# A change to a kernel

A Trainium2 kernel in raw Bass. Each change is traced through the code before it is run; then its result is given, and at the end why.

## The inputs

From the reference program:

~~~python
D_MODEL = 1024
BATCH = 1
SEQ = 128
DEPTH = 1
DEC_BATCH = 1
DEC_SEQ = 512
PAST_LEN = 128
GRID_W = 64
POS_BASE = 10000.0
LN_EPS = 1e-5
A_W = D_MODEL // 2
A_HEADS = 4
A_DH = A_W // A_HEADS
N_DIR = 2
CHUNK = 64
B_W = D_MODEL // 4
B_GROUPS = 4
B_GW = B_W // B_GROUPS
C_W = D_MODEL // 4
POOL_WINDOWS = (2, 4, 8, 16)
C_GROUPS = len(POOL_WINDOWS)
C_GW = C_W // C_GROUPS
N_BRANCH = 3
_SEG = (A_W, A_W, A_W, A_W, N_DIR * 2 * A_HEADS, B_W, C_W, N_BRANCH * D_MODEL)
IN_SPLITS = tuple(int(s) for s in np.cumsum(_SEG)[:-1])
W_IN_COLS = int(sum(_SEG))
N_GROUPS = 4
EXP_PER_GROUP = 4
N_EXPERTS = N_GROUPS * EXP_PER_GROUP
TOP_K_INNER = 2
D_EXPERT = D_MODEL // 2
DEEPNORM_ALPHA = (2 * DEPTH) ** 0.25
DEEPNORM_BETA = (8 * DEPTH) ** -0.25
kernel_name = "hybrid_mlstm_fourier_pool_hmoe_diffusion_step"
F32 = jnp.float32
~~~

The reference program's inputs, by name, type and shape:

~~~text
x_prompt: float32 [1, 128, 1024]
x_sample: float32 [1, 512, 1024]
c: float32 [1, 1024]
state_C: float32 [1, 1, 2, 4, 128, 128]
state_n: float32 [1, 1, 2, 4, 128]
state_m: float32 [1, 1, 2, 4]
c_ctx: float32 [1024]
ln_in_g: float32 [1024]
ln_in_b: float32 [1024]
w_mod: float32 [1, 1024, 6144]
b_mod: float32 [1, 6144]
w_in: float32 [1, 1024, 5648]
b_if: float32 [1, 2, 2, 4]
ln_a_g: float32 [1, 512]
w_pa: float32 [1, 512, 1024]
w_pb: float32 [1, 256, 1024]
w_pc: float32 [1, 256, 1024]
w_pool: float32 [1, 4, 64, 64]
pool_scale: float32 [1, 256]
w_out: float32 [1, 1024, 1024]
ln1_g: float32 [1, 1024]
ln1_b: float32 [1, 1024]
w_r1: float32 [1, 1024, 4]
b_r1: float32 [1, 4]
w_r2: float32 [1, 1024, 4, 4]
b_r2: float32 [1, 4, 4]
w_up: float32 [1, 16, 1024, 1024]
w_down: float32 [1, 16, 512, 1024]
ln2_g: float32 [1, 1024]
ln2_b: float32 [1, 1024]
~~~

## The kernel

This version passes the check below. Parts that the changes do not touch are left out, as marked.

~~~python
from contextlib import ExitStack
import numpy as np
import concourse.bass as bass
from concourse import mybir
F32 = mybir.dt.float32
F32R = mybir.dt.float32r
I32 = mybir.dt.int32
ALU = mybir.AluOpType
ACT = mybir.ActivationFunctionType
AX = mybir.AxisListType
P = 128
D = 1024
KD = D // P
T_CTX, T_LAT = 128, 512
T = T_CTX + T_LAT
NT = T // P
GRID_W = 64
POS_BASE = 10000.0
H, DH, NDIR = 4, 128, 2
HE = DH + 1
A_W, B_W, C_W = D // 2, D // 4, D // 4
GW = 64
WINDOWS = (2, 4, 8, 16)
COL_Q, COL_K, COL_V, COL_O = 0, A_W, 2 * A_W, 3 * A_W
COL_IF = 4 * A_W
COL_FP = COL_IF + NDIR * 2 * H
COL_G = COL_FP + B_W + C_W
NG, EPG = 4, 4
NE = NG * EPG
FE = D // 2
KF = FE // P
ALPHA = 2.0 ** 0.25
EPS = 1e-5
NEG = -1.0e30
BW = 512
ROWS = 36
MAXT = NE + (2 * T - NE) // P
PIECE = 1024
RING = 4
SLOT = KD * 512
PADW = 8 + T_CTX + 16 + T_LAT + 8
SEG = ((0, T_CTX, 8), (T_CTX, T_LAT, 8 + T_CTX + 16))
# ... lines 43 to 49 left out
    ch = np.arange(GW)
# ... lines 51 to 54 left out
    def positions(n):
        t = np.arange(n)
        a = 2 * np.pi * ((t[:, None] * t[None, :]) % n) / n
        return np.cos(a) / n ** 0.5, np.sin(a) / n ** 0.5
# ... lines 59 to 69 left out
    at, where = 0, {}
# ... lines 71 to 92 left out
    def fill(name, group):
        fills[name] = (group, used.get(group, 0))
        used[group] = used.get(group, 0) + 1
# ... lines 96 to 156 left out
UNITS = [(0, 0), (0, 1)] + [(j, d) for i in range(4) for d, j in ((0, 1 + i), (1, 4 - i))]
FIRST_VISIT = [not any(UNITS[v][0] == UNITS[u][0] for v in range(u)) for u in range(len(UNITS))]
STEPS = [(b, n, j) for b in (1, 2, 0) for n in range(2) for j in range(NT)]
def backbone(nc, where, x_prompt, x_sample, c, state_C, state_n, state_m, c_ctx, ln_in_g, ln_in_b, w_mod, b_mod, w_in,
# ... lines 161 to 163 left out
    x_spill = nc.dram_tensor("x_spill", (T, D), F32).ap()
    u2_rows = nc.dram_tensor("u2_rows", (T, D), F32).ap()
    mod_rows = nc.dram_tensor("mod_rows", (2, 6 * D), F32).ap()
    y_slots = nc.dram_tensor("y_slots", (MAXT * P, D), F32).ap()
    w_in0, w_mod0 = w_in[0], w_mod[0]
    def ktiles(w, c0, n):
        return w[:, c0:c0 + n].rearrange("(k p) n -> p k n", p=P)
    def gate(b, n):
        return ktiles(w_in0, COL_G + b * D + 512 * n, 512)
    def krows(w):
        return w[0].rearrange("(k p) n -> p k n", p=P)
# ... lines 175 to 183 left out
    for i, (name, src, _) in enumerate(mixer):
# ... lines 185 to 190 left out
    with ExitStack() as ctx:
        region_at = {}
        def sb(name, shape, dt=F32):
            region_at[name] = -(-nc.sbuf_base // 32) * 32
            return ctx.enter_context(nc.sbuf_tensor(name, shape, dt))
        def rounded(name, region, at, n):
            return nc.alloc_sbuf_tensor_at(name, [P, n], F32R, offset=region_at[region] + 4 * at)[:, :]
        def sem(name):
            return ctx.enter_context(nc.semaphore(name))
        ps = ctx.enter_context(nc.psum_tensor("ps", [P, 8, BW], F32))
# ... lines 201 to 216 left out
        UL = 2 * H * T + NT * H * HE
# ... lines 218 to 224 left out
        def k_columns(hi, lo):
            h = hi.rearrange("p (k t) -> p k t", k=KD)
            l = [x.rearrange("p (k t) -> p k t", k=4) for x in lo]
            return lambda k: (h[:, k], l[k // 4][:, k % 4])
        uT_parts = k_columns(uT_hi_t, uT_lo_t)
        mT_parts = k_columns(mT_hi_t, mT_lo_t)
        def const(name):
            a, n = where[name]
            return consts[:, a:a + n]
        ident = const("ident")
        smallat = [0]
        def cols(n):
            a = smallat[0]
            smallat[0] += n
            return small[:, a:a + n]
# ... lines 240 to 273 left out
        xgT = [rounded("xgT_hi", "R_m", D, D), rounded("xgT_lo", "R_u", SLOT, D)]
        y_sb = R_m[:, 2 * D:3 * D]
        sig_h = R_m[:, 3 * D:3 * D + FE]
        hid = R_m[:, 3 * D + FE:4 * D]
        hidT = [rounded("hidT_hi", "R_m", 4 * D, FE), rounded("hidT_lo", "R_m", 4 * D + FE, FE)]
        stage_up = [ring[:, SLOT + q * PIECE:SLOT + (q + 1) * PIECE] for q in range(4)]
        stage_down = [r[:, a:a + PIECE] for r in (R_p, R_h) for a in (0, PIECE)]
        w_hi_lo = [(rounded("wa_hi", "ring", 2 * SLOT, SLOT), rounded("wa_lo", "ring", 3 * SLOT, SLOT)),
                   (rounded("wb_hi", "ring", 0, SLOT), rounded("wb_lo", "R_d", 0, SLOT)),
                   (rounded("wd_hi", "R_d", SLOT, SLOT), rounded("wd_lo", "R_u", 0, SLOT))]
        rt_at = [0]
        def rt(*shape):
            n = int(np.prod(shape))
            a = rt_at[0]
            rt_at[0] += n
            assert rt_at[0] <= NT * A_W
            v = R_h[:, a:a + n]
            if len(shape) == 2:
                v = v.rearrange("p (a b) -> p a b", a=shape[0])
            if len(shape) == 3:
                v = v.rearrange("p (a b c) -> p a b c", a=shape[0], b=shape[1])
            return v
# ... lines 296 to 301 left out
        before = rt(NT + 1, NE)
        count, n_tiles, tile_end, tile_base = (rt(NE) for _ in range(4))
# ... lines 304 to 331 left out
        tile_idx = sb("tile_idx", [P, MAXT], I32)
        idx_now = sb("idx_now", [P, 1], I32)
        slot_idx = sb("slot_idx", [P, 2 * NT], I32)
        plan = sb("plan", [1, MAXT + 2], I32)
        numer_flat = numer[:, :, :].rearrange("p h d -> p (h d)")
        hst = head_stats[:, 0:120].rearrange("p (n s) -> p n s", n=20)
        hmv = head_stats[:, 120:160].rearrange("p (n s) -> p n s", n=20)
# ... lines 339 to 345 left out
        S = {n: sem(n) for n in (
# ... lines 347 to 352 left out
            "r_std", "r_var", "route_exp", "route_neg", "route_sel", "rows1_loaded",
            "rows2_loaded", "sig_done", "silu_done", "silu_ready", "state_loaded", "states_stored",
            "std_ready", "u2_ready", "u2_stored0", "u2_stored1", "unit_done", "up_full", "var_ready",
            "vec_loaded", "hi_done", "split_done", "w_hi_done", "w_split", "w_hi_free", "uT_ready", "wg_split", "mT_hi_ready", "proj_loaded", "hidT_lo_ready", "xgT_lo_ready", "wg_loaded", "wpool_loaded",
            "wr_loaded", "x1_pre", "x1_ready", "x_back", "x_loaded", "x_loaded1", "x_ready", "x_spilled", "xgT_full",
            "xgT_ready", "xn_ready", "y_ready", "y_stored", "ya_ready", "zeros_stored")}
        pair_loaded = [sem(f"pair_loaded_{j}") for j in range(NT)]
        piece_loaded = [sem(f"piece_loaded_{q}") for q in range(8)]
        block = ctx.enter_context(nc.Block())
        def begin(pe, name):
            g, u = fills[name]
            if u:
                pe.wait_ge(free[g], u)
        def filled(ins, name):
            ins.then_inc(full[fills[name][0]], 1)
        def take(eng, name):
            g, u = fills[name]
            eng.wait_ge(full[g], u + 1)
        def release(ins, name):
            ins.then_inc(free[fills[name][0]], 1)
        def was_read(eng, name):
            g, u = fills[name]
            eng.wait_ge(free[g], u + 1)
        class Counted:
            def __init__(self, eng, name):
                self.eng, self.sem, self.n = eng, S[name], 0
            def __call__(self, ins, wait=True):
                self.n += 1
                ins.then_inc(self.sem, 1)
                if wait:
                    self.eng.wait_ge(self.sem, self.n)
        def bank(b):
            return ps[:, b, :]
        def gbank(name):
            return int(fills[name][0][1])
        def weights(name, k=KD):
            a = loads[name][0]
            return ring[:, a * SLOT:(a + 1) * SLOT].rearrange("p (k n) -> p k n", k=k)
        def loaded(eng, name):
            slot, n = loads[name]
            eng.wait_ge(slot_loaded[slot], 16 * (n + 1))
        def split_weights(name):
            return w_hi[1 if name == ("out", 1) else 0], w_lo[loads[name][0]]
        next_chunk = {4: ("gate", 1, 1), 9: ("gate", 2, 0), 14: ("gate", 2, 1), 19: "o", 24: ("gate", 0, 1), 29: ("out", 0)}
        HALF = T // 2
        def half_cols(s):
            return slice(s * HALF, (s + 1) * HALF)
        def tok(j):
            return slice(j * P, (j + 1) * P)
        def stage(i, q):
            return stage_down[q] if i == 2 else stage_up[q]
        def piece_sem(i, q):
            return piece_loaded[4 + q] if i == 2 else piece_loaded[q]
        def seg(s):
            return slice(SEG[s][0], SEG[s][0] + SEG[s][1])
        @block.sync
        def _(sp):
            sp.dma_start(consts[:], consts_d).then_inc(S["consts_loaded"], 16)
            r = 0
            for v, n in ((c_ctx.rearrange("(k p) -> k p", p=P), 8), (c.rearrange("b (k p) -> (b k) p", p=P), 8),
                         (ln_a_g.rearrange("b (k p) -> (b k) p", p=P), 4), (pool_scale.rearrange("b (k p) -> (b k) p", p=P), 2)):
                sp.dma_start(vec_in[r:r + n, :], v).then_inc(S["vec_loaded"], 16)
                r += n
            for n, (name, src, slot, former) in enumerate(chunks):
                if name in projections:
                    w, nk, last = projections[name]
                    take(sp, last)
                    for k in range(nk):
                        sp.dma_start(proj_rows[k], w[0, k * P:(k + 1) * P, :]).then_inc(S["proj_loaded"], 16)
                if former is not None:
                    take(sp, former)
                if n == 1:
                    sp.dma_start(mod_sb, b_mod[0].partition_broadcast(2)).then_inc(S["bmod_loaded"], 16)
                if n == 2:
                    sp.dma_start(x_tok[:, 0], x_prompt[0]).then_inc(S["x_loaded"], 16)
                if n == 3:
                    sp.dma_start(x_tok[:, 1:NT], x_sample[0].rearrange("(j p) d -> p j d", p=P)).then_inc(S["x_loaded1"], 16)
                if n == 4:
                    sp.dma_start(pos_t, pos_d.rearrange("(j p) d -> p j d", p=P)).then_inc(S["pos_loaded"], 16)
                    sp.dma_start(g_in, ln_in_g.partition_broadcast(P)).then_inc(S["gb_loaded"], 16)
                    sp.dma_start(b_in, ln_in_b.partition_broadcast(P)).then_inc(S["gb_loaded"], 16)
                sp.dma_start(weights(name), src).then_inc(slot_loaded[slot], 16)
            def load_tile(e, s):
                up = w_up[0, bass.ds(e, 1)].rearrange("e (k p) n -> p (e k) n", p=P)
                down = w_down[0, bass.ds(e, 1)].rearrange("e (k p) n -> p (e k) n", p=P)
                for i in range(3):
                    for q in range(4):
                        src = down[:, q:q + 1, :] if i == 2 else up[:, 2 * q:2 * q + 2, i * FE:(i + 1) * FE]
                        if i == 1:
                            sp.wait_ge(S["split_done"], 12 * s + q + 1)
                        elif not isinstance(s, int):
                            sp.wait_ge(S["split_done"], 12 * s + q - 7 if i == 0 else 12 * s + q - 3)
                        elif i == 2 and q == 0:
                            take(sp, "lg")
                        elif i == 2 and q == 2:
                            take(sp, "slots")
                            sp.wait_ge(S["plan_ready"], 1)
                        sp.dma_start(stage(i, q).rearrange("p (k n) -> p k n", k=src.shape[1]), src).then_inc(piece_sem(i, q), 16)
            take(sp, ("out", NT - 1))
            load_tile(0, 0)
            total = sp.value_load(plan[0:1, MAXT:MAXT + 1], min_val=NE, max_val=MAXT)
            with sp.Fori(1, total) as s:
                e = sp.value_load(plan[0:1, bass.ds(s, 1)], min_val=0, max_val=NE - 1)
                load_tile(e, s)
        @block.gpsimd
        def _(pool):
            chain = Counted(pool, "pool_chain")
            cleared = Counted(pool, "cleared")
            cleared(nc.gpsimd.memset(R_h[:, 0:KD * 2 * ROWS], 0.0), wait=False)
            cleared(nc.gpsimd.memset(w_pool_sb, 0.0), wait=False)
            cleared(nc.gpsimd.memset(gate_bias[0:ROWS, :], 0.0), wait=False)
            cleared(nc.gpsimd.memset(decays[:], 0.0), wait=False)
            cleared(nc.gpsimd.memset(m0[0:ROWS, :], 0.0), wait=True)
            with nc.allow_non_contiguous_dma(reason="16 gate columns"):
                for d in range(NDIR):
                    for s in range(2):
                        c0 = COL_IF + d * 2 * H + s * H
                        pool.dma_start(w_gates[:, :, s * ROWS + 32 * d:s * ROWS + 32 * d + H],
                                       ktiles(w_in0, c0, H)).then_inc(S["wg_loaded"], 16)
                        pool.dma_start(gate_bias[32 * d:32 * d + H, s:s + 1],
                                       b_if[0, d, s].rearrange("(h a) -> h a", a=1)).then_inc(S["m0_loaded"], 16)
                    pool.dma_start(m0[32 * d:32 * d + H, :],
                                   state_m[0, 0, d].rearrange("(h a) -> h a", a=1)).then_inc(S["m0_loaded"], 16)
                for g in range(4):
                    o = 64 * (g % 2)
                    pool.dma_start(w_pool_sb[o:o + 64, g // 2, o:o + 64], w_pool[0, g]).then_inc(S["wpool_loaded"], 16)
                for d in range(NDIR):
                    pool.dma_start(C_lat[:, d, :, 0:DH], state_C[0, 0, d].rearrange("h d e -> d h e")).then_inc(S["state_loaded"], 16)
# ... lines 481 to 498 left out
            W = PADW
# ... lines 500 to 522 left out
            def gather(s):
                nc.gpsimd.tensor_copy(idx_now[:], tile_idx[:, bass.ds(s, 1)] if not isinstance(s, int)
                                      else tile_idx[:, s:s + 1]).then_inc(S["idx_col"], 1)
                pool.wait_ge(S["idx_col"], s + 1)
                nc.gpsimd.tensor_tensor(pool_scratch, const("one"), const("one"), ALU.add)
                nc.gpsimd.indirect_dma_start(out=xg, out_offset=None, in_=u2_rows,
                                             in_offset=bass.IndirectOffsetOnAxis(ap=idx_now[:, 0:1], axis=0)
                                             ).then_inc(S["gathered"], 16)
# ... lines 531 to 548 left out
        def _(act):
# ... lines 550 to 561 left out
            def round_chunk(name):
                m = split_no[name]
                loaded(act, name)
                for q in range(4):
                    if name == ("out", 1):
                        take(act, ("Y", 29))
                    elif m:
                        act.wait_ge(S["w_hi_free"], 4 * (m - 1) + q + 1)
                    nc.scalar.copy(split_weights(name)[0][:, 2 * q:2 * q + 2], weights(name)[:, 2 * q:2 * q + 2]
                                   ).then_inc(S["w_hi_done"], 1)
# ... lines 572 to 633 left out
            def merge_gate(s):
                if s in next_chunk:
                    round_chunk(next_chunk[s])
                take(act, ("G", s))
                if s >= 2:
                    was_read(act, ("Y", s - 2))
                release(nc.scalar.activation(gate_sb[:, s % 2], bank(0), ACT.Sigmoid), ("G", s))
# ... lines 641 to 687 left out
            for d in range(KD):
                for s in (1, 0):
                    name = ("mT", d, s)
                    take(act, name)
                    nc.scalar.copy(mT_parts(d)[0][:, seg(s)], bank(gbank(name))[:, 0:SEG[s][1]]).then_inc(S["mT_hi_ready"], 1)
            round_chunk(("out", 1))
            row_src = {"g1": ln1_g[0], "b1": ln1_b[0]}
# ... lines 695 to 698 left out
                row_src[f"gate2_{cnd}"] = mod_rows[cnd, 5 * D:6 * D]
            for n, dst in ROW1.items():
                act.dma_start(dst, row_src[n].partition_broadcast(P)).then_inc(S["rows1_loaded"], 16)
            def round_weights(s, i):
                if not isinstance(s, int):
                    if i < 2:
                        act.wait_ge(S["up_full"], 2 * s + i - 1)
                    else:
                        act.wait_ge(S["down_full"], 2 * s)
                for q in range(4):
                    act.wait_ge(piece_sem(i, q), 16 * s + 16 if i == 2 else 32 * s + 16 * (i + 1))
                    nc.scalar.copy(w_hi_lo[i][0][:, q * PIECE:(q + 1) * PIECE], stage(i, q)).then_inc(S["hi_done"], 1)
            for j in range(NT):
                act.wait_ge(S["r_var"], j + 1)
                nc.scalar.activation(rstd[:, j:j + 1], rstd[:, j:j + 1], ACT.Sqrt).then_inc(S["r_std"], 1)
                for k in range(2):
                    name = ("uT2", j, k)
                    take(act, name)
                    release(nc.scalar.copy(u2T[:, j % 2, 4 * k:4 * k + 4].rearrange("p k t -> p (k t)"), bank(2 + k)), name)
            def round_rows(s):
                act.wait_ge(S["xgT_full"], s + 1)
                nc.scalar.copy(xgT[0].rearrange("p (b n) -> p b n", b=2), ps[:, 4:6, :]).then_inc(S["xgT_ready"], 1)
            act.wait_ge(S["route_neg"], 1)
            nc.scalar.activation(route_a, route_a, ACT.Exp).then_inc(S["route_exp"], 1)
            act.wait_ge(S["route_sel"], 1)
            nc.scalar.activation(route_b, route_b, ACT.Exp).then_inc(S["fine_exp"], 1)
            for n, dst in ROW2.items():
                src = {"g2": ln2_g[0], "b2": ln2_b[0]}.get(n)
                act.dma_start(dst, (row_src[n] if src is None else src).partition_broadcast(P)).then_inc(S["rows2_loaded"], 16)
            round_weights(0, 0)
            round_weights(0, 1)
            round_rows(0)
            round_weights(0, 2)
            def expert_tile(s, last):
                act.wait_ge(S["up_full"], 2 * s + 1)
                nc.scalar.activation(sig_h, bank(0), ACT.Sigmoid).then_inc(S["sig_done"], 1)
                if not last:
                    round_weights(s + 1, 0)
                    round_rows(s + 1)
                act.wait_ge(S["hT_full"], s + 1)
                nc.scalar.copy(hidT[0], bank(6)).then_inc(S["hidT_ready"], 1)
                if not last:
                    round_weights(s + 1, 1)
                act.wait_ge(S["down_full"], 2 * s + 1)
                act.wait_ge(S["y_stored"], 16 * s + 1)
                nc.scalar.copy(y_sb[:, 0:BW], bank(2)).then_inc(S["y_ready"], 1)
                act.wait_ge(S["down_full"], 2 * s + 2)
                nc.scalar.copy(y_sb[:, BW:D], bank(3)).then_inc(S["y_ready"], 1)
                act.wait_ge(S["y_ready"], 2 * s + 2)
                act.dma_start(y_slots[bass.ds(s * P, P), :], y_sb).then_inc(S["y_stored"], 16)
                if not last:
                    round_weights(s + 1, 2)
            act.wait_ge(S["plan_ready"], 1)
            total = act.value_load(plan[0:1, MAXT:MAXT + 1], min_val=NE, max_val=MAXT)
            last = act.value_load(plan[0:1, MAXT + 1:MAXT + 2], min_val=NE - 1, max_val=MAXT - 1)
            with act.Fori(0, last) as s:
                expert_tile(s, False)
            expert_tile(last, True)
            act.wait_ge(S["y_stored"], total * 16 + 1)
            nc.scalar.copy(scratch1[0:1, 3:4], const("one")[0:1, :]).then_inc(S["experts_done"], 1)
            def scale_first(j):
                act.wait_ge(pair_loaded[j], 32)
                yp = y_pair[j][:, 0]
                nc.scalar.activation(yp, yp, ACT.Copy, scale=w12[:, 0, j:j + 1]).then_inc(S["y1_scaled"], 1)
# ... lines 763 to 780 left out
        def _(dve):
            ch = Counted(dve, "dve_chain")
            tt, ts, stt = nc.vector.tensor_tensor, nc.vector.tensor_scalar, nc.vector.scalar_tensor_tensor
            def norm_stats(src, jj):
                ch(nc.vector.bn_stats(stats[:, 0:6], src[:, 0:BW]), wait=False)
                ch(nc.vector.bn_stats(stats[:, 6:12], src[:, BW:D]))
                ch(nc.vector.bn_aggr(mv[:, 2 * jj:2 * jj + 2], stats))
# ... lines 788 to 795 left out
            def mod(c_):
                take(dve, ("mod", c_))
                release(tt(mod_sb[:, c_ * BW:(c_ + 1) * BW], ps[0:2, c_ % 2, :], mod_sb[:, c_ * BW:(c_ + 1) * BW], ALU.add),
                        ("mod", c_))
            def in_stats(j):
                if j:
                    ch(tt(x_tok[:, j], x_tok[:, j], pos_t[:, j - 1], ALU.add))
                norm_stats(x_tok[:, j], j)
            def normalise(j):
                ch(ts(x_tok[:, j], x_tok[:, j], mv[:, 2 * j:2 * j + 1], rstd[:, j:j + 1], ALU.subtract, ALU.mult))
                tt(x_tok[:, j], x_tok[:, j], g_in, ALU.mult).then_inc(S["xn_ready"], 1)
# ... lines 807 to 860 left out
            def split_chunk(name):
                m = split_no[name]
                hi, lo = split_weights(name)
                for q in range(4):
                    dve.wait_ge(S["w_hi_done"], 4 * m + q + 1)
                    at = slice(2 * q, 2 * q + 2)
                    tt(lo[:, at], weights(name)[:, at], hi[:, at].bitcast(F32), ALU.subtract).then_inc(S["w_split"], 1)
# ... lines 868 to 881 left out
            def scans(out, initial_lat, initial_ctx, data0, data1, op0):
                for lo, hi, step in ((0, ROWS, 1), (32, ROWS, -1)):
                    for s in range(2):
                        n = SEG[s][1]
                        d0 = data0[lo:hi, 0:1].to_broadcast([hi - lo, n]) if data0 is one else data0[lo:hi, seg(s)][:, ::step]
                        init = (initial_lat if s else initial_ctx)
                        init = init if isinstance(init, float) else init[lo:hi, :]
                        ch(nc.vector.tensor_tensor_scan(out[lo:hi, seg(s)][:, ::step], d0, data1[lo:hi, seg(s)][:, ::step],
                                                        init, op0, ALU.add if op0 == ALU.mult else ALU.max))
# ... lines 891 to 894 left out
            M = rows[4]
# ... lines 896 to 907 left out
            def per_tile(a):
                return a[0:ROWS, :].rearrange("p (j a) -> p j a", a=1).to_broadcast([ROWS, NT, P])
# ... lines 910 to 919 left out
            def merge_step(s):
                b, n, j = STEPS[s]
                dst = merged[:, j, n * BW:(n + 1) * BW]
                take(dve, ("Y", s))
                was_read(dve, ("G", s))
                release(tt(dst if b == 1 else gated, gate_sb[:, s % 2], bank(1), ALU.mult), ("Y", s))
                was_read(dve, ("Y", s))
                if s == len(STEPS) - 1:
                    tt(dst, dst, gated, ALU.add).then_inc(S["merged_ready"], 1)
                elif b != 1:
                    ch(tt(dst, dst, gated, ALU.add))
# ... lines 931 to 1019 left out
            for j in range(NT):
# ... lines 1021 to 1030 left out
                norm_stats(rj, j)
                ts(rstd[:, j:j + 1], mv[:, 2 * j + 1:2 * j + 2], EPS, None, ALU.add).then_inc(S["r_var"], 1)
                dve.wait_ge(S["r_std"], j + 1)
                ch(nc.vector.reciprocal(rstd[:, j:j + 1], rstd[:, j:j + 1]))
                ts(rj, rj, mv[:, 2 * j:2 * j + 1], rstd[:, j:j + 1], ALU.subtract, ALU.mult).then_inc(S["x1_pre"], 1)
                dve.wait_ge(S["x1_pre"], j + 1)
                if j == 1:
# ... lines 1038 to 1040 left out
                    take(dve, ("uT2", j - 2, 1))
                ch(tt(u2[:, j % 2], rj, ROW1[f"scale2_{c_}"], ALU.mult))
                tt(u2[:, j % 2], u2[:, j % 2], ROW1[f"shift2_{c_}"], ALU.add).then_inc(S["u2_ready"], 1)
            def remainder(s, i, pieces):
                for q in pieces:
                    dve.wait_ge(S["hi_done"], 12 * s + 4 * i + q + 1)
                    at = slice(q * PIECE, (q + 1) * PIECE)
                    tt(w_hi_lo[i][1][:, at], stage(i, q), w_hi_lo[i][0][:, at].bitcast(F32), ALU.subtract).then_inc(S["split_done"], 1)
            dve.wait_ge(S["wr_loaded"], 16 * 4)
            dve.wait_ge(S["x1_ready"], NT)
            take(dve, "lg")
# ... lines 1052 to 1056 left out
            def col(a, n=NG):
                return a.rearrange("p (j a) -> p j a", a=1).to_broadcast([P, NT, n])
            pri = const("pri").rearrange("p (a n) -> p a n", a=1).to_broadcast([P, NT, NG])
            def first_max(values, mx, onehot):
                ch(nc.vector.tensor_reduce(mx, values, AX.X, ALU.max))
                ch(tt(onehot, values, col(mx), ALU.is_equal))
                ch(tt(onehot, onehot, pri, ALU.mult))
                ch(nc.vector.tensor_reduce(mtmp, onehot, AX.X, ALU.max))
                ch(tt(onehot, onehot, col(mtmp), ALU.is_equal))
            first_max(lc, m1, g_hot)
            tt(route_a3, lc, col(m1), ALU.subtract).then_inc(S["route_neg"], 1)
            dve.wait_ge(S["route_exp"], 1)
            ch(nc.vector.tensor_reduce(g_val, route_a3, AX.X, ALU.add))
# ... lines 1070 to 1115 left out
            for n_ in range(2 * NT):
                ch(ts(hot_place[:, n_], const("iota"), mr[:, n_:n_ + 1], None, ALU.is_equal), wait=False)
                i = ts(hot_tile[:, n_], const("tiles")[:, 0:MAXT], mt[:, n_:n_ + 1], const("tok")[:, n_ % NT:n_ % NT + 1],
                       ALU.is_equal, ALU.mult)
# ... lines 1120 to 1122 left out
            ch(nc.vector.tensor_reduce(tile_exp[0:1, :], tile_cmp[0:1], AX.X, ALU.add))
            ch(ts(plan[:, 0:MAXT], tile_exp[0:1, :], float(NE - 1), None, ALU.min))
            ch(nc.vector.tensor_copy(plan[:, MAXT:MAXT + 1], tile_end[0:1, NE - 1:NE]))
            ts(plan[:, MAXT + 1:MAXT + 2], tile_end[0:1, NE - 1:NE], 1.0, None, ALU.subtract).then_inc(S["plan_ready"], 1)
            remainder(0, 0, range(2))
            take(dve, "slots")
            release(nc.vector.tensor_copy(tile_idx[:], bank(1)[:, 0:MAXT]), "slots")
            nc.vector.memset(scratch1[0:1, 2:3], 0.0).then_inc(S["y_stored"], 1)
            def remainder_rows(s):
                dve.wait_ge(S["xgT_ready"], s + 1)
                tt(xgT[1].rearrange("p (b n) -> p b n", b=2), ps[:, 4:6, :], xgT[0].bitcast(F32).rearrange("p (b n) -> p b n", b=2),
                   ALU.subtract).then_inc(S["xgT_lo_ready"], 1)
            remainder(0, 0, range(2, 4))
            remainder(0, 1, range(4))
            dve.wait_ge(S["u2_stored0"], 16 * 3)
            dve.wait_ge(S["u2_stored1"], 16 * 2)
            remainder_rows(0)
            remainder(0, 2, range(4))
            def expert_tile(s, last):
                dve.wait_ge(S["sig_done"], s + 1)
                nc.vector.tensor_tensor(sig_h, sig_h, bank(0), ALU.mult).then_inc(S["silu_done"], 1)
                if not last:
                    remainder(s + 1, 0, range(3))
                dve.wait_ge(S["up_full"], 2 * s + 2)
                dve.wait_ge(S["silu_done"], s + 1)
                nc.vector.tensor_tensor(hid, sig_h, bank(1), ALU.mult).then_inc(S["hid_ready"], 1)
                dve.wait_ge(S["hidT_ready"], s + 1)
                tt(hidT[1], bank(6), hidT[0].bitcast(F32), ALU.subtract).then_inc(S["hidT_lo_ready"], 1)
                if not last:
                    remainder(s + 1, 0, range(3, 4))
                    remainder_rows(s + 1)
                    remainder(s + 1, 1, range(4))
                    remainder(s + 1, 2, range(4))
            dve.wait_ge(S["plan_ready"], 1)
            last = dve.value_load(plan[0:1, MAXT + 1:MAXT + 2], min_val=NE - 1, max_val=MAXT - 1)
            with dve.Fori(0, last) as s:
                expert_tile(s, False)
            expert_tile(last, True)
            dve.wait_ge(S["rows2_loaded"], 16 * 4)
            for j in range(NT):
                yp = y_pair[j]
# ... lines 1164 to 1169 left out
                norm_stats(x_tok[:, j], j)
                ts(rstd[:, j:j + 1], mv[:, 2 * j + 1:2 * j + 2], EPS, None, ALU.add).then_inc(S["f_var"], 1)
                dve.wait_ge(S["f_std"], j + 1)
                ch(nc.vector.reciprocal(rstd[:, j:j + 1], rstd[:, j:j + 1]))
# ... lines 1174 to 1179 left out
        def _(pe):
            mm, tr = nc.tensor.matmul, nc.tensor.transpose
            def product(out, name, lhs, rhs, n):
                for k in range(n):
                    i = mm(out, lhs(k), rhs(k), start=(k == 0), stop=(k == n - 1))
                return i
# ... lines 1186 to 1191 left out
            def modulation(c_):
                name = ("mod", c_)
                begin(pe, name)
                loaded(pe, name)
                w = weights(name)
                filled(product(ps[0:2, c_ % 2, :], name, lambda k: cond[:, k], lambda k: w[:, k], KD), name)
# ... lines 1198 to 1243 left out
            def token_major(out, name, chunk, parts, j, first, last):
                w = split_weights(chunk)
                for k in range(KD):
                    if first and k % 2 == 0:
                        pe.wait_ge(S["w_split"], 4 * split_no[chunk] + k // 2 + 1)
                    for a, b in ((0, 0), (1, 0), (0, 1)):
                        i = mm(out, parts(k)[a][:, tok(j)], w[b][:, k], start=(k == 0 and a + b == 0), stop=(k == KD - 1 and b == 1))
                        if last and k % 2 and a == 1:
                            i.then_inc(S["w_hi_free"], 1)
                return i
# ... lines 1254 to 1312 left out
            def merge_step(s):
                gates(s)
                projected(s)
            def gates(s):
                b, n, j = STEPS[s]
                begin(pe, ("G", s))
                filled(token_major(bank(0), ("G", s), ("gate", b, n), uT_parts, j, j == 0, j == NT - 1), ("G", s))
# ... lines 1320 to 1347 left out
                def heads(name, b0, lhs, rhs):
                    begin(pe, name)
                    for h in range(H):
                        i = mm(ps[:, b0 + h // 2, (h % 2) * HE:(h % 2) * HE + HE], lhs(h), rhs(h), start=True, stop=True)
                    filled(i, name)
# ... lines 1353 to 1438 left out
            def transpose_rows(s):
                pe.wait_ge(S["gathered"], 16 * (s + 1))
                for d in range(KD):
                    i = tr(bank(4 + d // 4)[:, (d % 4) * P:(d % 4) * P + P], xg[:, d * P:(d + 1) * P], ident)
                i.then_inc(S["xgT_full"], 1)
            transpose_rows(0)
            def split_product(out, lhs, rhs, n, n0=0):
                for k in range(n):
                    for a, b in ((0, 0), (0, 1), (1, 0)):
                        i = mm(out, lhs[a][:, k * P:(k + 1) * P], rhs[b][:, k, n0:n0 + BW],
                               start=(k == 0 and a + b == 0), stop=(k == n - 1 and a == 1))
                return i
            wv_ = [[w.rearrange("p (k n) -> p k n", k=KD if i < 2 else KF) for w in pair] for i, pair in enumerate(w_hi_lo)]
            def expert_tile(s, last):
                pe.wait_ge(S["xgT_lo_ready"], s + 1)
                for i in range(2):
                    pe.wait_ge(S["split_done"], 12 * s + 4 * (i + 1))
                    split_product(bank(i), xgT, wv_[i], KD).then_inc(S["up_full"], 1)
                if not last:
                    transpose_rows(s + 1)
                pe.wait_ge(S["hid_ready"], s + 1)
                for k in range(KF):
                    i = tr(bank(6)[:, k * P:(k + 1) * P], hid[:, k * P:(k + 1) * P], ident)
                i.then_inc(S["hT_full"], 1)
                pe.wait_ge(S["hidT_lo_ready"], s + 1)
                pe.wait_ge(S["split_done"], 12 * s + 12)
                for n in range(2):
                    split_product(bank(2 + n), hidT, wv_[2], KF, n * BW).then_inc(S["down_full"], 1)
            pe.wait_ge(S["plan_ready"], 1)
            last = pe.value_load(plan[0:1, MAXT + 1:MAXT + 2], min_val=NE - 1, max_val=MAXT - 1)
            with pe.Fori(0, last) as s:
                expert_tile(s, False)
            expert_tile(last, True)
_INS = ["x_prompt", "x_sample", "c", "state_C", "state_n", "state_m", "c_ctx", "ln_in_g", "ln_in_b", "w_mod", "b_mod",
        "w_in", "b_if", "ln_a_g", "w_pa", "w_pb", "w_pc", "w_pool", "pool_scale", "w_out", "ln1_g", "ln1_b", "w_r1",
        "b_r1", "w_r2", "b_r2", "w_up", "w_down", "ln2_g", "ln2_b"]
_OUTS = [(1, T_CTX, D), (1, T_LAT, D), (1, 1, NDIR, H, DH, DH), (1, 1, NDIR, H, DH), (1, 1, NDIR, H)]
def kernel(**inputs):
# ... lines 1477 to 1481 left out
    for name, a in [(n, inputs[n]) for n in _INS] + [("consts", consts), ("dft", dft), ("inv", inv), ("pos", pos)]:
        a = np.ascontiguousarray(a)
        arrays[f"in_{name}"] = a
        args.append(nc.dram_tensor(f"in_{name}", a.shape, mybir.dt.from_np(a.dtype), kind="ExternalInput").ap())
    for i, shape in enumerate(_OUTS):
        args.append(nc.dram_tensor(f"out_{i}", shape, F32, kind="ExternalOutput").ap())
# ... lines 1488 to 1491 left out
~~~

## The check

Each version is built for the chip and then run in the instruction-level simulator with its race detector on. The run must end, and the outputs must be finite and agree with the reference within bounds. A version can fail by a data race, a semaphore race, a deadlock, NaN or inf, wrong values, a read of memory that it has not written, or a refusal by the build. The simulator fills memory that was never written with NaN and refuses most reads of bytes that still belong to an earlier tile. The race detector takes semaphore waits and drains, with what follows from them, as order. Queue order serves between TensorE's matmuls and transposes, except in the row-tile case below; on another engine it does not order a compute instruction's write after an earlier compute instruction's read, whatever the distance. It also counts as data races, when nothing orders them, two engines on one PSUM bank and 32-partition quadrant, reads included; two matmuls from different row tiles of one tiling mode into one bank and quadrant; and two Pool instructions in which different Q7 cores both read or both write the same 16 partitions, the cores being counted from each operand's start partition. A wait on an engine's compute instruction covers its earlier compute instructions. Most reads of SBUF or PSUM bytes last written under another tensor's name are refused, padding included.

## Change 1, to the kernel above

~~~diff
--- before.py
+++ after.py
@@ -332,7 +332,7 @@
         tile_idx = sb("tile_idx", [P, MAXT], I32)
         idx_now = sb("idx_now", [P, 1], I32)
         slot_idx = sb("slot_idx", [P, 2 * NT], I32)
-        plan = sb("plan", [1, MAXT + 2], I32)
+        plan = sb("plan", [1, MAXT + 3], I32)
         numer_flat = numer[:, :, :].rearrange("p h d -> p (h d)")
         hst = head_stats[:, 0:120].rearrange("p (n s) -> p n s", n=20)
         hmv = head_stats[:, 120:160].rearrange("p (n s) -> p n s", n=20)
@@ -353,7 +353,7 @@
             "r_std", "r_var", "route_exp", "route_neg", "route_sel", "rows1_loaded",
             "rows2_loaded", "sig_done", "silu_done", "silu_ready", "state_loaded", "states_stored",
             "std_ready", "u2_ready", "u2_stored0", "u2_stored1", "unit_done", "up_full", "var_ready",
-            "vec_loaded", "hi_done", "split_done", "w_hi_done", "w_split", "w_hi_free", "uT_ready", "wg_split", "mT_hi_ready", "proj_loaded", "hidT_lo_ready", "xgT_lo_ready", "wg_loaded", "wpool_loaded",
+            "vec_loaded", "up_hi", "down_hi", "up_split", "down_split", "w_hi_done", "w_split", "w_hi_free", "uT_ready", "wg_split", "mT_hi_ready", "proj_loaded", "hidT_lo_ready", "xgT_lo_ready", "wg_loaded", "wpool_loaded",
             "wr_loaded", "x1_pre", "x1_ready", "x_back", "x_loaded", "x_loaded1", "x_ready", "x_spilled", "xgT_full",
             "xgT_ready", "xn_ready", "y_ready", "y_stored", "ya_ready", "zeros_stored")}
         pair_loaded = [sem(f"pair_loaded_{j}") for j in range(NT)]
@@ -432,28 +432,32 @@
                     sp.dma_start(g_in, ln_in_g.partition_broadcast(P)).then_inc(S["gb_loaded"], 16)
                     sp.dma_start(b_in, ln_in_b.partition_broadcast(P)).then_inc(S["gb_loaded"], 16)
                 sp.dma_start(weights(name), src).then_inc(slot_loaded[slot], 16)
-            def load_tile(e, s):
+            def load_up(e):
                 up = w_up[0, bass.ds(e, 1)].rearrange("e (k p) n -> p (e k) n", p=P)
+                for i in range(2):
+                    for q in range(4):
+                        if i or not isinstance(e, int) or e:
+                            sp.wait_ge(S["up_split"], 8 * e + q + 1 if i else 8 * e + q - 3)
+                        sp.dma_start(stage(i, q).rearrange("p (k n) -> p k n", k=2), up[:, 2 * q:2 * q + 2, i * FE:(i + 1) * FE]
+                                     ).then_inc(piece_sem(i, q), 16)
+            def load_down(e, split):
                 down = w_down[0, bass.ds(e, 1)].rearrange("e (k p) n -> p (e k) n", p=P)
-                for i in range(3):
-                    for q in range(4):
-                        src = down[:, q:q + 1, :] if i == 2 else up[:, 2 * q:2 * q + 2, i * FE:(i + 1) * FE]
-                        if i == 1:
-                            sp.wait_ge(S["split_done"], 12 * s + q + 1)
-                        elif not isinstance(s, int):
-                            sp.wait_ge(S["split_done"], 12 * s + q - 7 if i == 0 else 12 * s + q - 3)
-                        elif i == 2 and q == 0:
-                            take(sp, "lg")
-                        elif i == 2 and q == 2:
-                            take(sp, "slots")
-                            sp.wait_ge(S["plan_ready"], 1)
-                        sp.dma_start(stage(i, q).rearrange("p (k n) -> p k n", k=src.shape[1]), src).then_inc(piece_sem(i, q), 16)
+                for q in range(4):
+                    if split is not None:
+                        sp.wait_ge(S["down_split"], split + q)
+                    elif q == 2:
+                        take(sp, "slots")
+                        sp.wait_ge(S["plan_ready"], 1)
+                    sp.dma_start(stage(2, q).rearrange("p (k n) -> p k n", k=1), down[:, q:q + 1, :]).then_inc(piece_sem(2, q), 16)
             take(sp, ("out", NT - 1))
-            load_tile(0, 0)
-            total = sp.value_load(plan[0:1, MAXT:MAXT + 1], min_val=NE, max_val=MAXT)
-            with sp.Fori(1, total) as s:
-                e = sp.value_load(plan[0:1, bass.ds(s, 1)], min_val=0, max_val=NE - 1)
-                load_tile(e, s)
+            load_up(0)
+            take(sp, "lg")
+            load_down(0, None)
+            load_up(1)
+            with sp.Fori(2, NE) as e:
+                load_up(e)
+                load_down(e - 1, 4 * e - 7)
+            load_down(NE - 1, 4 * NE - 7)
         @block.gpsimd
         def _(pool):
             chain = Counted(pool, "pool_chain")
@@ -699,15 +703,14 @@
                 row_src[f"gate2_{cnd}"] = mod_rows[cnd, 5 * D:6 * D]
             for n, dst in ROW1.items():
                 act.dma_start(dst, row_src[n].partition_broadcast(P)).then_inc(S["rows1_loaded"], 16)
-            def round_weights(s, i):
-                if not isinstance(s, int):
-                    if i < 2:
-                        act.wait_ge(S["up_full"], 2 * s + i - 1)
-                    else:
-                        act.wait_ge(S["down_full"], 2 * s)
+            def round_up(e, i, pieces):
+                for q in pieces:
+                    act.wait_ge(piece_sem(i, q), 32 * e + 16 * (i + 1))
+                    nc.scalar.copy(w_hi_lo[i][0][:, q * PIECE:(q + 1) * PIECE], stage(i, q)).then_inc(S["up_hi"], 1)
+            def round_down(e):
                 for q in range(4):
-                    act.wait_ge(piece_sem(i, q), 16 * s + 16 if i == 2 else 32 * s + 16 * (i + 1))
-                    nc.scalar.copy(w_hi_lo[i][0][:, q * PIECE:(q + 1) * PIECE], stage(i, q)).then_inc(S["hi_done"], 1)
+                    act.wait_ge(piece_sem(2, q), 16 * e + 16)
+                    nc.scalar.copy(w_hi_lo[2][0][:, q * PIECE:(q + 1) * PIECE], stage(2, q)).then_inc(S["down_hi"], 1)
             for j in range(NT):
                 act.wait_ge(S["r_var"], j + 1)
                 nc.scalar.activation(rstd[:, j:j + 1], rstd[:, j:j + 1], ACT.Sqrt).then_inc(S["r_std"], 1)
@@ -725,20 +728,10 @@
             for n, dst in ROW2.items():
                 src = {"g2": ln2_g[0], "b2": ln2_b[0]}.get(n)
                 act.dma_start(dst, (row_src[n] if src is None else src).partition_broadcast(P)).then_inc(S["rows2_loaded"], 16)
-            round_weights(0, 0)
-            round_weights(0, 1)
+            round_up(0, 0, range(4))
+            round_up(0, 1, range(4))
             round_rows(0)
-            round_weights(0, 2)
-            def expert_tile(s, last):
-                act.wait_ge(S["up_full"], 2 * s + 1)
-                nc.scalar.activation(sig_h, bank(0), ACT.Sigmoid).then_inc(S["sig_done"], 1)
-                if not last:
-                    round_weights(s + 1, 0)
-                    round_rows(s + 1)
-                act.wait_ge(S["hT_full"], s + 1)
-                nc.scalar.copy(hidT[0], bank(6)).then_inc(S["hidT_ready"], 1)
-                if not last:
-                    round_weights(s + 1, 1)
+            def evict(s):
                 act.wait_ge(S["down_full"], 2 * s + 1)
                 act.wait_ge(S["y_stored"], 16 * s + 1)
                 nc.scalar.copy(y_sb[:, 0:BW], bank(2)).then_inc(S["y_ready"], 1)
@@ -746,14 +739,42 @@
                 nc.scalar.copy(y_sb[:, BW:D], bank(3)).then_inc(S["y_ready"], 1)
                 act.wait_ge(S["y_ready"], 2 * s + 2)
                 act.dma_start(y_slots[bass.ds(s * P, P), :], y_sb).then_inc(S["y_stored"], 16)
+            def expert_tile(s, first=False, last=False, former=None):
+                e = 0 if first else act.value_load(plan[0:1, bass.ds(s, 1)], min_val=0, max_val=NE - 1)
+                if not first:
+                    e_former = act.value_load(plan[0:1, bass.ds(s - 1, 1)], min_val=0, max_val=NE - 1)
                 if not last:
-                    round_weights(s + 1, 2)
+                    e_next = act.value_load(plan[0:1, bass.ds(s + 1, 1)], min_val=0, max_val=NE - 1)
+                act.wait_ge(S["up_full"], 2 * s + 1)
+                nc.scalar.activation(sig_h, bank(0), ACT.Sigmoid).then_inc(S["sig_done"], 1)
+                if not last:
+                    with act.If(e_next > e):
+                        round_up(e_next, 0, range(4))
+                        act.wait_ge(S["up_full"], 2 * s + 2)
+                        round_up(e_next, 1, range(2))
+                    act.end_ifs()
+                    round_rows(s + 1)
+                    with act.If(e_next > e):
+                        round_up(e_next, 1, range(2, 4))
+                    act.end_ifs()
+                if not first:
+                    evict(s - 1 if former is None else former)
+                act.wait_ge(S["hT_full"], s + 1)
+                nc.scalar.copy(hidT[0], bank(6)).then_inc(S["hidT_ready"], 1)
+                if first:
+                    round_down(0)
+                else:
+                    with act.If(e > e_former):
+                        round_down(e)
+                    act.end_ifs()
             act.wait_ge(S["plan_ready"], 1)
             total = act.value_load(plan[0:1, MAXT:MAXT + 1], min_val=NE, max_val=MAXT)
             last = act.value_load(plan[0:1, MAXT + 1:MAXT + 2], min_val=NE - 1, max_val=MAXT - 1)
-            with act.Fori(0, last) as s:
-                expert_tile(s, False)
-            expert_tile(last, True)
+            expert_tile(0, first=True)
+            with act.Fori(1, last) as s:
+                expert_tile(s)
+            expert_tile(last, last=True, former=act.value_load(plan[0:1, MAXT + 2:MAXT + 3], min_val=NE - 2, max_val=MAXT - 2))
+            evict(last)
             act.wait_ge(S["y_stored"], total * 16 + 1)
             nc.scalar.copy(scratch1[0:1, 3:4], const("one")[0:1, :]).then_inc(S["experts_done"], 1)
             def scale_first(j):
@@ -1041,11 +1062,16 @@
                     take(dve, ("uT2", j - 2, 1))
                 ch(tt(u2[:, j % 2], rj, ROW1[f"scale2_{c_}"], ALU.mult))
                 tt(u2[:, j % 2], u2[:, j % 2], ROW1[f"shift2_{c_}"], ALU.add).then_inc(S["u2_ready"], 1)
-            def remainder(s, i, pieces):
+            def remainder_up(e, i, pieces):
                 for q in pieces:
-                    dve.wait_ge(S["hi_done"], 12 * s + 4 * i + q + 1)
+                    dve.wait_ge(S["up_hi"], 8 * e + 4 * i + q + 1)
                     at = slice(q * PIECE, (q + 1) * PIECE)
-                    tt(w_hi_lo[i][1][:, at], stage(i, q), w_hi_lo[i][0][:, at].bitcast(F32), ALU.subtract).then_inc(S["split_done"], 1)
+                    tt(w_hi_lo[i][1][:, at], stage(i, q), w_hi_lo[i][0][:, at].bitcast(F32), ALU.subtract).then_inc(S["up_split"], 1)
+            def remainder_down(e):
+                for q in range(4):
+                    dve.wait_ge(S["down_hi"], 4 * e + q + 1)
+                    at = slice(q * PIECE, (q + 1) * PIECE)
+                    tt(w_hi_lo[2][1][:, at], stage(2, q), w_hi_lo[2][0][:, at].bitcast(F32), ALU.subtract).then_inc(S["down_split"], 1)
             dve.wait_ge(S["wr_loaded"], 16 * 4)
             dve.wait_ge(S["x1_ready"], NT)
             take(dve, "lg")
@@ -1123,8 +1149,9 @@
             ch(nc.vector.tensor_reduce(tile_exp[0:1, :], tile_cmp[0:1], AX.X, ALU.add))
             ch(ts(plan[:, 0:MAXT], tile_exp[0:1, :], float(NE - 1), None, ALU.min))
             ch(nc.vector.tensor_copy(plan[:, MAXT:MAXT + 1], tile_end[0:1, NE - 1:NE]))
+            ch(ts(plan[:, MAXT + 2:MAXT + 3], tile_end[0:1, NE - 1:NE], 2.0, None, ALU.subtract))
             ts(plan[:, MAXT + 1:MAXT + 2], tile_end[0:1, NE - 1:NE], 1.0, None, ALU.subtract).then_inc(S["plan_ready"], 1)
-            remainder(0, 0, range(2))
+            remainder_up(0, 0, range(2))
             take(dve, "slots")
             release(nc.vector.tensor_copy(tile_idx[:], bank(1)[:, 0:MAXT]), "slots")
             nc.vector.memset(scratch1[0:1, 2:3], 0.0).then_inc(S["y_stored"], 1)
@@ -1132,32 +1159,53 @@
                 dve.wait_ge(S["xgT_ready"], s + 1)
                 tt(xgT[1].rearrange("p (b n) -> p b n", b=2), ps[:, 4:6, :], xgT[0].bitcast(F32).rearrange("p (b n) -> p b n", b=2),
                    ALU.subtract).then_inc(S["xgT_lo_ready"], 1)
-            remainder(0, 0, range(2, 4))
-            remainder(0, 1, range(4))
+            remainder_up(0, 0, range(2, 4))
+            remainder_up(0, 1, range(4))
             dve.wait_ge(S["u2_stored0"], 16 * 3)
             dve.wait_ge(S["u2_stored1"], 16 * 2)
             remainder_rows(0)
-            remainder(0, 2, range(4))
-            def expert_tile(s, last):
+            def expert_tile(s, first=False, last=False):
+                e = 0 if first else dve.value_load(plan[0:1, bass.ds(s, 1)], min_val=0, max_val=NE - 1)
+                if not first:
+                    e_former = dve.value_load(plan[0:1, bass.ds(s - 1, 1)], min_val=0, max_val=NE - 1)
+                if not last:
+                    e_next = dve.value_load(plan[0:1, bass.ds(s + 1, 1)], min_val=0, max_val=NE - 1)
                 dve.wait_ge(S["sig_done"], s + 1)
+                if not first:
+                    dve.wait_ge(S["down_split"], 4 * e_former + 4)
                 nc.vector.tensor_tensor(sig_h, sig_h, bank(0), ALU.mult).then_inc(S["silu_done"], 1)
                 if not last:
-                    remainder(s + 1, 0, range(3))
+                    with dve.If(e_next > e):
+                        remainder_up(e_next, 0, range(4))
+                    dve.end_ifs()
                 dve.wait_ge(S["up_full"], 2 * s + 2)
                 dve.wait_ge(S["silu_done"], s + 1)
                 nc.vector.tensor_tensor(hid, sig_h, bank(1), ALU.mult).then_inc(S["hid_ready"], 1)
+                if not last:
+                    with dve.If(e_next > e):
+                        remainder_up(e_next, 1, range(2))
+                    dve.end_ifs()
+                    dve.wait_ge(S["up_split"], 8 * e_next + 4)
+                    remainder_rows(s + 1)
+                    with dve.If(e_next > e):
+                        remainder_up(e_next, 1, range(2, 4))
+                    dve.end_ifs()
                 dve.wait_ge(S["hidT_ready"], s + 1)
+                if not last:
+                    dve.wait_ge(S["up_split"], 8 * e_next + 8)
                 tt(hidT[1], bank(6), hidT[0].bitcast(F32), ALU.subtract).then_inc(S["hidT_lo_ready"], 1)
-                if not last:
-                    remainder(s + 1, 0, range(3, 4))
-                    remainder_rows(s + 1)
-                    remainder(s + 1, 1, range(4))
-                    remainder(s + 1, 2, range(4))
+                if first:
+                    remainder_down(0)
+                else:
+                    with dve.If(e > e_former):
+                        remainder_down(e)
+                    dve.end_ifs()
             dve.wait_ge(S["plan_ready"], 1)
             last = dve.value_load(plan[0:1, MAXT + 1:MAXT + 2], min_val=NE - 1, max_val=MAXT - 1)
-            with dve.Fori(0, last) as s:
-                expert_tile(s, False)
-            expert_tile(last, True)
+            expert_tile(0, first=True)
+            with dve.Fori(1, last) as s:
+                expert_tile(s)
+            expert_tile(last, last=True)
             dve.wait_ge(S["rows2_loaded"], 16 * 4)
             for j in range(NT):
                 yp = y_pair[j]
@@ -1449,26 +1497,37 @@
                                start=(k == 0 and a + b == 0), stop=(k == n - 1 and a == 1))
                 return i
             wv_ = [[w.rearrange("p (k n) -> p k n", k=KD if i < 2 else KF) for w in pair] for i, pair in enumerate(w_hi_lo)]
-            def expert_tile(s, last):
+            def down_product():
+                for n in range(2):
+                    split_product(bank(2 + n), hidT, wv_[2], KF, n * BW).then_inc(S["down_full"], 1)
+            def expert_tile(s, first=False, last=False):
                 pe.wait_ge(S["xgT_lo_ready"], s + 1)
-                for i in range(2):
-                    pe.wait_ge(S["split_done"], 12 * s + 4 * (i + 1))
-                    split_product(bank(i), xgT, wv_[i], KD).then_inc(S["up_full"], 1)
+                if first:
+                    pe.wait_ge(S["up_split"], 4)
+                split_product(bank(0), xgT, wv_[0], KD).then_inc(S["up_full"], 1)
+                if first:
+                    pe.wait_ge(S["up_split"], 8)
+                else:
+                    pe.wait_ge(S["hidT_lo_ready"], s)
+                split_product(bank(1), xgT, wv_[1], KD).then_inc(S["up_full"], 1)
                 if not last:
                     transpose_rows(s + 1)
+                if not first:
+                    pe.wait_ge(S["silu_done"], s + 1)
+                    down_product()
                 pe.wait_ge(S["hid_ready"], s + 1)
                 for k in range(KF):
                     i = tr(bank(6)[:, k * P:(k + 1) * P], hid[:, k * P:(k + 1) * P], ident)
                 i.then_inc(S["hT_full"], 1)
-                pe.wait_ge(S["hidT_lo_ready"], s + 1)
-                pe.wait_ge(S["split_done"], 12 * s + 12)
-                for n in range(2):
-                    split_product(bank(2 + n), hidT, wv_[2], KF, n * BW).then_inc(S["down_full"], 1)
             pe.wait_ge(S["plan_ready"], 1)
             last = pe.value_load(plan[0:1, MAXT + 1:MAXT + 2], min_val=NE - 1, max_val=MAXT - 1)
-            with pe.Fori(0, last) as s:
-                expert_tile(s, False)
-            expert_tile(last, True)
+            expert_tile(0, first=True)
+            with pe.Fori(1, last) as s:
+                expert_tile(s)
+            expert_tile(last, last=True)
+            pe.wait_ge(S["hidT_lo_ready"], last + 1)
+            pe.wait_ge(S["down_split"], 4 * NE)
+            down_product()
 _INS = ["x_prompt", "x_sample", "c", "state_C", "state_n", "state_m", "c_ctx", "ln_in_g", "ln_in_b", "w_mod", "b_mod",
         "w_in", "b_if", "ln_a_g", "w_pa", "w_pb", "w_pc", "w_pool", "pool_scale", "w_out", "ln1_g", "ln1_b", "w_r1",
         "b_r1", "w_r2", "b_r2", "w_up", "w_down", "ln2_g", "ln2_b"]
~~~

### Trace

1. Hunks in the diff's order.
 - `plan`: one more I32 column, `MAXT + 2`.
 - Semaphores: `hi_done` and `split_done` become `up_hi`, `down_hi`, `up_split`, `down_split`.
 - SP: `load_tile` becomes `load_up(e)` and `load_down(e, split)`, called per expert; buffers `stage_up`, `stage_down`; semaphores `piece_loaded`.
 - ACT: `round_weights` becomes `round_up` and `round_down`. `evict` moves one tile later. Weight rounding sits under `act.If`. Banks 0, 2, 3, 4, 5, 6.
 - DVE: `remainder` is split in two; the new plan column is written; `expert_tile` has `If` blocks and new `up_split`/`down_split` waits.
 - PE: `down_product` for tile s-1 now runs inside tile s; a tail follows the loop.

2. Plan column. `ts(plan[:, MAXT + 2:MAXT + 3], ..., 2.0, None, ALU.subtract)` goes through `ch`, which increments and waits, and it precedes the instruction that increments `plan_ready`. ACT waits `plan_ready` before reading it. `MAXT` is 16 + 1264 // 128 = 25, so `plan` is [1, 28] and column 27 is inside. `tile_idx` and the other loads keep their indices. The growth is 4 bytes. It is written before the first read under the same name.

3. Up-weight counts. For expert e, `up_hi` and `up_split` grow by 8: pieces 0..3 for i=0, then 4..7 for i=1. `load_up(0)` with i=0 has no wait; with i=1 it waits for `up_split` >= q+1, the remainder that read `stage(0, q)`. `load_up(1)` with i=0 waits 8+q-3 = 5+q, the expert-0 i=1 remainder. Its i=1 waits 9+q. Each remainder waits `up_hi` first, so both readers of a stage piece are behind the wait. `piece_sem(i, q)` reaches 32e+16(i+1), and only one transfer per piece semaphore is in flight. The overwrites are ordered.

4. Do weight overwrites run under a product? `round_up(e_next, 0, ...)` follows `act.wait_ge(S["up_full"], 2 * s + 1)`, the end of the bank-0 product that reads `wa`. `round_up(e_next, 1, ...)` follows `up_full` >= 2s+2. For `wd`, `round_down(e)` follows `hT_full` >= s+1, and on PE the transposes come after `down_product()` of tile s-1. The DVE low parts follow the matching high counts. Closed by `up_full` for i=0 and i=1, and by `hT_full` for `wd`.

5. Does PE read weights before they are split? For tile s+1, PE waits `xgT_lo_ready` >= s+2, and DVE issues that after `dve.wait_ge(S["up_split"], 8 * e_next + 4)`. The second product waits `hidT_lo_ready` >= s+1, which follows `8 * e_next + 8`. `down_product` follows `silu_done`, which follows `down_split` >= `4 * e_former + 4`. Order holds.

6. PSUM and `hidT`. Bank 2 is rewritten in tile s for tile s-1; `evict(s-2)` ran in ACT's tile s-1 before its `hidT_ready`, DVE's `hidT_lo_ready` follows that, and PE waited `hidT_lo_ready` >= s. Bank 6 has the same closing wait. `hidT[0]` is rewritten after `hT_full` >= s+1, hence after `down_product` of s-1. Banks 0 and 1 are rewritten after `xgT_lo_ready`, which DVE issues after the silu and `hid` reads. Banks 4 and 5: PE transposes row s+1 after having waited `xgT_lo_ready` >= s+1, and ACT's earlier reads precede that. No collision is visible. The calls of `gather` are left out; the printed `gather` and `xgT_full` are unchanged.

7. SP order against the consumers, one tile per expert. After `load_up(1)`, trip e=2 does `load_up(2)` and then `load_down(1, 1)`. `load_up(2)` with i=1 waits for 8*2+0+1 = 17, i.e. the first piece of `remainder_up(2, 0)`. Suppose expert 1 has one tile, s=1. ACT in that tile runs `round_up(2, 0)`, the i=1 pieces, then `evict(0)`, the copy, and last `round_down(1)`. DVE runs `remainder_up(2, 0)` early, giving 17 to 20, and SP goes on to `load_down(1)`. That waits `down_split` >= 1+q, supplied by expert 0. This case runs.

8. The same with two tiles for expert 1, s=1 and s=2. At s=1, `plan[1]` is 1, `plan[0]` is 0 and `plan[2]` is 1. On ACT `e_next > e` is false, so no `round_up(2, ...)`. `e > e_former` is true, so `round_down(1)` waits `piece_sem(2, q)` >= 16*1+16 = 32. `load_down(0)` brought it to 16; the next 16 come only from `load_down(1)`.
 SP is in `load_up(2)`. Its i=0 waits of 13..16 are met by expert 1's own i=1 remainders, run in tile 0. Its i=1, q=0 wait is 17, and `up_split` stands at 16. The 17th increment is `remainder_up(2, 0)`, which DVE runs only where `e_next > e`, in tile 2, after `up_hi` from ACT's tile 2.
 ACT cannot reach tile 2: it stands in tile 1 on 32. DVE stands in `remainder_down(1)` on `down_hi` >= 5. SP stands at 17, in front of `load_down(1)`. The cycle is closed: SP needs ACT's next tile, ACT needs SP's next load.

9. Which experts are affected? For any e in 1..14, `load_down(e)` is issued after `load_up(e + 1)`, whose i=1 loads need the last tile of e, while `round_down(e)` sits in its first tile. Expert 0 is exempt, since `load_down(0, None)` precedes `load_up(1)`. Expert 15 is exempt, since `load_down(NE - 1, ...)` follows the loop. So one middle expert with two tiles is enough.

10. Does the data give one? There are T = 640 tokens with 2 choices each, 1280 assignments over 16 experts, a mean of 80 per expert; a second tile needs more than 128. The route lines are partly left out. One group per token is taken by `first_max`, then two of its four experts, and the tokens share modulation vectors per condition, so even shares are unlikely. A group taken by 257 tokens already has 514 assignments over four experts, above 128 on average. The plan allows up to 25 tiles against 16, and saving repeated weight loads only matters where an expert repeats. A repeat among fourteen middle experts is likely but not certain from printed lines.

11. Weighing. Memory order, PSUM and plan accesses close. The issue order `load_up(e)` then `load_down(e - 1, 4 * e - 7)` closes only for single-tile middle experts. On a repeated middle expert the stall occurs on every schedule, as it rests on semaphore counts alone. The forecast is a hang, at the first such expert's first tile.

Verdict before the run: it deadlocks (chance of passing: 14 in 100).

### Result

The version deadlocked.

~~~text
DeadlockException: Deadlock detected!
simulate(): machine quiescent with 45 timeline(s) still parked — deadlock:
  core 0 I-1280: parked on SemWait { wait: SyncWait { sync_type: semaphore, id: 226, ant_name: Some("piece_loaded_4"), wait_mode: sem_ge_reg, wait_value: None, wait_reg: Some("Activation_tmp_1277") }, receive_overhead_ns: 8 }
  core 0 I-2855: parked on SemWait { wait: SyncWait { sync_type: semaphore, id: 188, ant_name: Some("down_hi"), wait_mode: sem_ge_reg, wait_value: None, wait_reg: Some("DVE_tmp_2852") }, receive_overhead_ns: 7 }
  core 0 I-424: parked on SemWait { wait: SyncWait { sync_type: semaphore, id: 210, ant_name: Some("xgT_full"), wait_mode: sem_ge_reg, wait_value: None, wait_reg: Some("Pool_Pool___fori_417_i_snap_420") }, receive_overhead_ns: 8 }
  core 0 I-6129: parked on SemWait { wait: SyncWait { sync_type: semaphore, id: 175, ant_name: Some("silu_done"), wait_mode: sem_ge_reg, wait_value: None, wait_reg: Some("PE_tmp_6063") }, receive_overhead_ns: 29 }
[cut]
~~~

## Trying a fix

Step 8 found this cycle: ACT's `piece_loaded_4` and DVE's `down_hi` are its waits; PE's `silu_done` and Pool's `xgT_full` follow. SP's line is not in the cut message. `load_down(e - 1, ...)` must precede `load_up(e)`, whose second half needs expert e-1's last tile.

~~~diff
--- before.py
+++ after.py
@@ -456,6 +456,6 @@
             load_up(1)
             with sp.Fori(2, NE) as e:
+                load_down(e - 1, 4 * e - 7)
                 load_up(e)
-                load_down(e - 1, 4 * e - 7)
             load_down(NE - 1, 4 * NE - 7)
         @block.gpsimd
~~~

`load_down(e - 1, 4 * e - 7)` now waits only for `remainder_down(e - 2)`, in the first tile of expert e-2, so expert e-1's first tile gets its down pieces however many tiles follow. `load_up(e)` still precedes its use in the last tile of e-1. Counts, buffers and space are unchanged. The remaining risk is a race or deadlock in later tiles that the stall hid; the printed waits appear to close those. Chance of passing: 86 in 100.

The patched version passed the check.

The run confirms that the order of the two calls was the fault; the patched version was not run on a chip. The patch cures it and keeps the loads per expert. The own waits of `load_down(e - 1, 4 * e - 7)` end in the first tile of expert e-2, but in SP's queue it also stands behind `load_up(e - 1)`, whose waits end in the last tile of expert e-2, still before expert e-1's first tile. Where expert e-2 has one tile, the i=0 loads of `load_up(e)` now also wait for `remainder_down(e - 2)` at the end of that tile; with more tiles that count is reached before their own. The cycle only requires `load_down(e - 1, ...)` to precede the second half of `load_up(e)`, not all of it: the i=0 waits end in the last tile of expert e-2. Placing `load_down` between the two halves would by the printed waits break the cycle too.

## Why change 1 failed

SP issues loads in program order, so a wait ahead of a load must be met by work that does not need that load. Before the change `load_tile` ran once per tile and issued each tile's down pieces before the next tile's up pieces, so a repeated expert made no difference. A chip would hang too: the waits in the code cannot be met, and the Trainium skill's page on debugging hangs names unsatisfiable semaphore waits as a cause.

The trace in hindsight. The forecast was right, by the right cause. Step 8 decided it, with the counts 16 against 17 on `up_split` and 16 against 32 on the down piece; steps 7 and 9 bound it to experts 1 to 14. Step 10 was a guess, since the routing lines are partly left out; by steps 7 to 9 this order stalls only on a repeated middle expert, so the deadlock, which swapping the two calls alone removed, implies one, though the printed part of the message gives no tile or expert number. Steps 3 to 6 found no race; the patched version, which keeps those waits and changes only the order of SP's loads, bears that out in the simulator for these inputs.

To carry over. When a prefetch queue is keyed by item while its consumers run a variable number of steps per item, check each in-order wait ahead of a load: its increments must come from work that does not need that load, with an item repeated as a test case.
